# A change to a kernel

A Trainium2 kernel in Tile for eight cores. Each change is traced through the code before it is run; then its result is given, and at the end why.

## The inputs

From the reference program:

~~~python
D_MODEL = 2048
BATCH = 1
SEQ = 1024
DEPTH = 1
CTX_LEN = 256
GRID_W = 64
MIX_WIDTH = D_MODEL
M_WIDTH = MIX_WIDTH // 2
R_WIDTH = MIX_WIDTH - M_WIDTH
M_HEADS = 4
M_DV = M_WIDTH // M_HEADS
M_DQK = M_DV // 2
M_QK = M_HEADS * M_DQK
M_CHUNK = 64
R_BLOCKS = 16
R_BLOCK = R_WIDTH // R_BLOCKS
CONV_W = 4
CONV_PAD = (1, 2)
LRU_C = 8.0
EPS = 1e-6
IN_SIZES = (M_QK, M_QK, M_WIDTH, M_WIDTH, M_WIDTH, 4 * M_HEADS, R_WIDTH, R_WIDTH)
IN_WIDTH = sum(IN_SIZES)
IN_SPLITS = [int(s) for s in np.cumsum(IN_SIZES)[:-1]]
kernel_name = 'hymba_mlstm_rglru_prefix_dit'
_first_inputs = setup_float32
_narrow_inputs = setup_float32
~~~

The reference program's inputs, by name, type and shape, before any split over the cores:

~~~text
x: bfloat16 [1, 1024, 2048]
c: bfloat16 [1, 2048]
ctx: bfloat16 [1, 256, 2048]
c_ctx: bfloat16 [2048]
w_mod: bfloat16 [1, 2048, 6144]
b_mod: bfloat16 [1, 6144]
norm_g: bfloat16 [1, 2048]
w_in: bfloat16 [1, 2048, 6160]
b_gate: bfloat16 [1, 16]
conv_qk_w: bfloat16 [1, 4, 1024]
conv_qk_b: bfloat16 [1, 1024]
m_norm_g: bfloat16 [1, 1024]
conv_r_w: bfloat16 [1, 4, 1024]
conv_r_b: bfloat16 [1, 1024]
w_rg: bfloat16 [1, 2, 2, 16, 64, 64]
b_rg: bfloat16 [1, 2, 2, 1024]
lru_lambda: bfloat16 [1, 2, 1024]
w_out: bfloat16 [1, 2048, 2048]
final_g: bfloat16 [2048]
~~~

## The kernel

This version passes the check below. Parts that the changes do not touch are left out, as marked.

~~~python
from concourse import mybir
import concourse.bass as bass
from concourse.libnrt import PhysicalAddress, get_dma_mask_from_physical, logical_to_physical_core_id
import math
bf = mybir.dt.bfloat16
f32 = mybir.dt.float32
ACT = mybir.ActivationFunctionType
OP = mybir.AluOpType
GROUPS = [list(range(8))]
AXES = ("core_a", "core_b", "hbm")
EPS = 1e-6
def input_shard_spec():
    return {
        "ctx": (None, AXES, None),
        "conv_r_w": (None, None, AXES),
        "conv_r_b": (None, AXES),
        "w_rg": (None, None, None, AXES, None, None),
        "b_rg": (None, None, None, AXES),
        "lru_lambda": (None, None, AXES),
        "m_norm_g": (None, AXES),
    }
def kernel(tc, ins, outs):
    nc = tc.nc
    pid = nc.partition_id()
    head = pid // 2
    half = pid % 2
    V, S, G, T = nc.vector, nc.scalar, nc.gpsimd, nc.tensor
    with (
        tc.sbuf_pool(name="sb", bufs=1) as sb,
        tc.psum_pool(name="ps", bufs=8) as psp,
        tc.tile_pool(name="dr", bufs=1, space=bass.MemoryType.DRAM) as dr,
    ):
        def st(shape, dt=f32, name=None, tag=None, bufs=None):
            kw = {}
            if tag is not None:
                kw["tag"] = tag
            if bufs is not None:
                kw["bufs"] = bufs
            return sb.tile(shape, dt, name=name, **kw)
        def bank(name, dt=f32):
            return psp.tile([128, 512 if dt == f32 else 1024], dt, name=name, tag="b")
        def mm(out, lhsT, rhs, start, stop):
            T.matmul(out, lhsT, rhs, start=start, stop=stop, skip_group_check=True)
        def gate(tile_ap, src):
            G.tensor_copy(out=tile_ap, in_=src)
        onesf = st([128, 128], f32, "onesf")
        G.memset(onesf[:], 1.0)
        identf = st([128, 128], f32, "identf")
        G.affine_select(out=identf[:], in_=onesf[:], pattern=[[-1, 128]], compare_op=OP.is_equal, fill=0.0, base=0, channel_multiplier=1)
        ident = st([128, 128], bf, "ident")
        V.tensor_copy(out=ident[:], in_=identf[:])
        epst = st([128, 1], f32, "epst")
# ... lines 53 to 77 left out
        wrg = st([128, 16, 128], bf, "wrg", tag="wrg")
        def wload(t, c0, off, n=4):
            for i in range(n):
                m = 16 // n
                nc.sync.dma_start(out=t[:, i * m:(i + 1) * m, c0:c0 + 128], in_=win[:, i * m:(i + 1) * m, bass.ds(off, 128)])
# ... lines 83 to 87 left out
        G.affine_select(out=tri[:, 0, :], in_=onesf[:], pattern=[[1, 128]], compare_op=OP.is_ge, fill=0.0, base=0, channel_multiplier=-1)
        G.affine_select(out=tri[:, 1, :], in_=onesf[:], pattern=[[-1, 128]], compare_op=OP.is_ge, fill=0.0, base=0, channel_multiplier=1)
        trib = st([128, 2, 128], bf, "trib")
        G.tensor_copy(out=trib[:], in_=tri[:])
        LKC = math.log(0.25 * 128 ** -0.5)
# ... lines 93 to 95 left out
        S.activation(out=cth[:], in_=cc[:], func=ACT.Tanh, scale=0.5)
        cs = st([128, 16, 2], bf, "cs")
        V.scalar_tensor_tensor(out=cs[:].rearrange("p k v -> p v k"), in0=cth[:], scalar=1.0, in1=cc[:], op0=OP.add, op1=OP.mult)
# ... lines 99 to 105 left out
        V.tensor_copy(out=vta[:], in_=vpa[:, 0:64])
        bmod, ng = vta[:, 0:48], vta[:, 48:64]
        modl = st([128, 4, 2], f32, "modl")
        V.tensor_scalar(out=modl[:], in0=mps[:, 0:8].rearrange("p (g v) -> p g v", v=2), scalar1=0.5, scalar2=None, op0=OP.mult)
# ... lines 110 to 126 left out
        wrgd = st([128, 4, 128], bf, "wrgd")
# ... lines 128 to 135 left out
        fgh = st([128, 1024], bf, "fgh")
        nc.sync.dma_start(out=fgh[:], in_=ins["final_g"][bass.ds(half * 1024, 1024)].partition_broadcast(128))
        with tc.collective(replica_groups=GROUPS, shared_outs=[modg[:]], sems=1) as c:
            (r,) = c.sems
            c.remote_dma_broadcast_einops(modg[:], modl[:], remote_sem=r, repeat="R p g v -> S p R g v")
            c.wait_inc(r, 16, acquire=[modg[:]])
        mg = modg[:].rearrange("p r g v -> p (r g) v")
        s1 = st([128, 16, 2], f32, "s1")
        s2 = st([128, 16, 2], f32, "s2")
        V.tensor_tensor(out=s2[:], in0=mg[:, 0:16, :], in1=bmod[:, 0:16].unsqueeze(2).broadcast_to([128, 16, 2]), op=OP.add)
        V.tensor_tensor(out=s1[:], in0=mg[:, 16:32, :], in1=bmod[:, 16:32].unsqueeze(2).broadcast_to([128, 16, 2]), op=OP.add)
        V.scalar_tensor_tensor(out=s1[:], in0=s1[:], scalar=1.0, in1=ng.unsqueeze(2).broadcast_to([128, 16, 2]), op0=OP.add, op1=OP.mult)
# ... lines 148 to 150 left out
        S.activation(out=ssx[:, 2:3], in_=epst[:], func=ACT.Sqrt)
        S.activation(out=junk2[:], in_=cx[:], func=ACT.Square, accum_out=ssx[0:32, 1:2])
        S.activation(out=ssx[0:32, 3:4], in_=ssx[0:32, 1:2], func=ACT.Sqrt, scale=1.0 / 2048, bias=epst[0:32, :])
        S.activation(out=junk[:, 0:1024], in_=xo[:, 0:1024], func=ACT.Square, accum_out=ssx[:, 0:1])
        V.scalar_tensor_tensor(out=junk[:, 1024:2048], in0=xo[:, 1024:2048], scalar=1.0, in1=xo[:, 1024:2048], op0=OP.mult, op1=OP.mult, accum_out=ssx[:, 4:5])
        V.tensor_tensor(out=ssx[:, 5:6], in0=ssx[:, 0:1], in1=ssx[:, 4:5], op=OP.add)
        S.activation(out=ssx[:, 2:3], in_=ssx[:, 5:6], func=ACT.Sqrt, scale=1.0 / 2048, bias=epst[:])
        V.reciprocal(out=ssx[:, 2:3], in_=ssx[:, 2:3])
        V.reciprocal(out=ssx[0:32, 3:4], in_=ssx[0:32, 3:4])
        xn = st([128, 2048], bf, "xn", tag="xcv")
        cn = st([32, 2048], bf, "cn", tag="a1")
        V.tensor_scalar(out=xn[:], in0=xo[:], scalar1=ssx[:, 2:3], scalar2=None, op0=OP.mult)
        V.tensor_scalar(out=cn[:], in0=cx[:], scalar1=ssx[0:32, 3:4], scalar2=None, op0=OP.mult)
        hxs = [st([128, 4, 160], bf, f"hxs{i}", tag=("tr", "ti", "th", "a2")[i]) for i in range(4)]
        hx = [st([128, 8, 4, 160], bf, f"hx{i}", tag=f"hx{i}") for i in range(4)]
        tcp = bank("tcp", bf)
        for k in range(16):
            T.transpose(tcp[:, k * 32:(k + 1) * 32], cn[:, k * 128:(k + 1) * 128], ident[0:32, 0:32])
        for i in range(4):
            tp = bank(f"tp{i}", bf)
            for kk in range(4):
                k = i * 4 + kk
                T.transpose(tp[:, kk * 128:(kk + 1) * 128], xn[:, k * 128:(k + 1) * 128], ident[:])
            for kk in range(4):
                k = i * 4 + kk
                V.tensor_scalar(out=hxs[i][:, kk, 0:128], in0=tp[:, kk * 128:(kk + 1) * 128], scalar1=s1[:, k, 0:1], scalar2=s2[:, k, 0:1], op0=OP.mult, op1=OP.add)
                S.activation(out=hxs[i][:, kk, 128:160], in_=tcp[:, k * 32:(k + 1) * 32], func=ACT.Identity, scale=s1[:, k, 1:2], bias=s2[:, k, 1:2])
        gate(wqk[0:1, 0:1, 0:1], hxs[3][0:1, 3:4, 0:1])
        wload(wqk, 0, qoff, 2)
        hg = hxs[3][0:1, 3, 0:1]
        gate(vec[32:33, 0:1], hg)
        gate(wv[0:1, 0, 128:129], hg)
        V.tensor_copy(out=wv[:, :, 128:132], in_=wg16[:, :, bass.ds(head, 4, step=4)])
        bgs = st([128, 4], f32, "bgs")
        gate(bgs[0:1, 0:1], hg)
        V.tensor_copy(out=bgs[:], in_=bg16[:, bass.ds(head, 4, step=4)])
        gBs = st([128, 128], bf, "gBs")
        gate(gBs[0:1, 0:1], hg)
        V.tensor_scalar(out=gBs[:], in0=gB[:], scalar1=0.25, scalar2=None, op0=OP.mult)
        with tc.collective(replica_groups=GROUPS, shared_outs=[h[:] for h in hx], sems=4) as c:
            for i in range(4):
                c.remote_dma_broadcast_einops(hx[i][:], hxs[i][:], remote_sem=c.sems[i], repeat="R p k t -> S p R k t")
            for i in range(4):
                c.wait_inc(c.sems[i], 16, acquire=[hx[i][:]])
        hc = [st([128, 4, 8, 32], bf, f"hc{i}") for i in range(4)]
        for i in range(4):
            V.tensor_copy(out=hc[i][:].rearrange("p k r t -> p r k t"), in_=hx[i][:, :, :, 128:160])
        def lat(k, r0, nr):
            return hx[k // 4][:, r0:r0 + nr, k % 4, 0:128]
        def ctxk(k, r0, nr):
            return hc[k // 4][:, k % 4, r0:r0 + nr, :].rearrange("p a b -> p (a b)")
        vps = bank("vps", bf)
        T.transpose(vps[:, 0:64], vec[:], ident[0:64, 0:64])
        vt_ = st([128, 32], f32, "vecT")
        V.tensor_copy(out=vt_[:], in_=vps[:, 0:32])
        cw = {"q": vt_[:, 0:4], "r": vt_[:, 5:9]}
        cb = {"q": vt_[:, 4:5], "r": vt_[:, 9:10]}
        brg = vt_[:, 10:14]
        lam = vt_[:, 14:16]
# ... lines 210 to 215 left out
        V.tensor_scalar(out=hcb[:], in0=cb["q"], scalar1=0.5, scalar2=None, op0=OP.mult)
        hb = st([128, 4], f32, "hb")
        V.tensor_scalar(out=hb[:], in0=brg, scalar1=0.5, scalar2=None, op0=OP.mult)
# ... lines 219 to 236 left out
        for i in range(4):
# ... lines 238 to 240 left out
            S.copy(vt[:, i * 3:i * 3 + m, 0:128], pv[:, :, 0:128])
        def padded(name):
            lt = st([128, 1027], bf, name + "_l", tag="pl", bufs=2)
            ct = st([128, 259], bf, name + "_c", tag="pc", bufs=2)
            for t, n in ((lt, 1027), (ct, 259)):
                G.memset(t[:, 0:1], 0.0)
                G.memset(t[:, n - 2:n], 0.0)
            return lt, ct
        def conv(lt, ct, key):
            for src, s0, o, n in ((ct, 0, 0, 256), (lt, 0, 256, 512), (lt, 512, 768, 512)):
                p = bank(f"cv{key}{o}")
                for j in range(4):
                    mm(p[:, 0:n], dgw[key][:, j, :], src[:, s0 + j:s0 + j + n], start=(j == 0), stop=(j == 3))
                yield p[:, 0:n], o, n
# ... lines 255 to 260 left out
        qkp = [bank(f"qkp{h}") for h in range(3)]
        def pass2(h, k0, k1):
            for k in range(k0, k1):
                if h < 2:
                    mm(qkp[h][:], wqk[:, k, :], lat(k, h * 4, 4), start=(k == 0), stop=(k == 15))
                else:
                    mm(qkp[h][:, 0:256], wqk[:, k, :], ctxk(k, 0, 8), start=(k == 0), stop=(k == 15))
            if k1 == 16:
                if h < 2:
                    S.copy(lt[:, 1 + h * 512:513 + h * 512], qkp[h][:])
                else:
                    S.copy(ct[:, 1:257], qkp[h][:, 0:256])
# ... lines 273 to 275 left out
        V.tensor_copy(out=gfl[:, 20:22], in_=lam)
        V.tensor_copy(out=gi[:, 0, :], in_=ga[:, :, 0])
        V.tensor_copy(out=gi[:, 1, 0:2], in_=ga[:, 1::-1, 2])
        V.tensor_copy(out=gi[:, 1, 2:10], in_=ga[:, 9:1:-1, 2])
        V.tensor_copy(out=gf[:, 0, :], in_=ga[:, :, 1])
        V.tensor_copy(out=gf[:, 1, 0:2], in_=ga[:, 1::-1, 3])
        V.tensor_copy(out=gf[:, 1, 2:10], in_=ga[:, 9:1:-1, 3])
# ... lines 283 to 285 left out
        S.activation(out=e0[:], in_=gfl[:], func=ACT.Abs)
        S.activation(out=e0[:], in_=e0[:], func=ACT.Exp, scale=-1.0)
        S.activation(out=e1[:], in_=e0[:], func=ACT.Ln, bias=1.0)
        V.scalar_tensor_tensor(out=lf[:].rearrange("p a b -> p (a b)"), in0=gfl[:, 0:20], scalar=0.0, in1=e1[:, 0:20], op0=OP.min, op1=OP.subtract)
        sm = st([128, 12], f32, "sm")
        V.tensor_scalar(out=sm[:, 6:8], in0=lam, scalar1=-1.0, scalar2=0.0, op0=OP.mult, op1=OP.max)
        V.tensor_tensor(out=sm[:, 6:8], in0=sm[:, 6:8], in1=e1[:, 20:22], op=OP.add)
        V.tensor_scalar(out=sm[:, 8:10], in0=sm[:, 6:8], scalar1=-4.0, scalar2=None, op0=OP.mult)
        V.tensor_scalar(out=sm[:, 10:12], in0=sm[:, 6:8], scalar1=4.0, scalar2=None, op0=OP.mult)
# ... lines 295 to 301 left out
        V.tensor_copy(out=bt[:], in_=gp[:, 0:40].rearrange("p (x a b) -> p x a b", x=2, a=2))
        at = st([128, 2, 10], f32, "at")
        V.tensor_tensor(out=at[:], in0=gi[:], in1=bt[:, 0], op=OP.subtract)
# ... lines 305 to 308 left out
        A = st([10, 2, 128], f32, "A")
        V.tensor_tensor_scan(out=A[:, 0, :], data0=gp2[0:10, 0:128], data1=onesf[0:10, :], initial=-3.0e38, op0=OP.max, op1=OP.mult)
        V.tensor_tensor_scan(out=A[:, 1, ::-1], data0=gp2[0:10, 255:127:-1], data1=onesf[0:10, :], initial=-3.0e38, op0=OP.max, op1=OP.mult)
        dg = st([10, 2, 10], f32, "dg")
        V.tensor_scalar(out=dg[:, 0, :], in0=identf[0:10, 0:10], scalar1=A[:, 0, 127:128], scalar2=None, op0=OP.mult)
        V.tensor_scalar(out=dg[:, 1, :], in0=identf[0:10, 0:10], scalar1=A[:, 1, 0:1], scalar2=None, op0=OP.mult)
# ... lines 315 to 320 left out
        V.tensor_copy(out=al[:, 0], in_=gp3[:, 0:20].rearrange("p (a b) -> p a b", a=2))
        V.tensor_copy(out=al[:, 1], in_=gp3[:, 32:52].rearrange("p (a b) -> p a b", a=2))
        mp = st([128, 2, 11], f32, "mp")
        V.memset(mp[:, :, 0:1], 0.0)
        for d in range(2):
            V.tensor_tensor_scan(out=mp[:, d, 1:11], data0=al[:, 0, d, :], data1=bt[:, 1, d, :], initial=0.0, op0=OP.max, op1=OP.add)
        mpv = mp[:, :, 0:10]
        ex = st([128, 4, 2, 10], f32, "ex")
        mx = st([128, 2, 2, 10], f32, "mx")
        V.tensor_tensor(out=mx[:, 0], in0=mpv, in1=al[:, 1], op=OP.max)
        V.tensor_tensor(out=mx[:, 1], in0=mpv, in1=al[:, 0], op=OP.max)
        V.tensor_tensor(out=ex[:, 0], in0=mpv, in1=mx[:, 0], op=OP.subtract)
        V.scalar_tensor_tensor(out=ex[:, 1], in0=bt[:, 0], scalar=-1.0, in1=mx[:, 0], op0=OP.mult, op1=OP.subtract)
        V.scalar_tensor_tensor(out=ex[:, 2], in0=at[:], scalar=LKC, in1=mx[:, 1], op0=OP.add, op1=OP.subtract)
        V.tensor_tensor(out=ex[:, 3], in0=mpv, in1=mx[:, 1], op=OP.subtract)
        S.activation(out=ex[:], in_=ex[:], func=ACT.Exp)
        inter, enm, wgt, dec = (ex[:, i] for i in range(4))
        qx = st([128, 2, 10], f32, "qx")
        V.tensor_tensor(out=qx[:], in0=mpv, in1=at[:], op=OP.max)
        scr = dr.tile([10, 2, 128], f32, name="scr")
        nc.sync.dma_start(out=scr[:], in_=A[:])
        AB = st([128, 8, 2, 128], f32, "AB", tag="t8a")
        nc.sync.dma_start(out=AB[:], in_=scr[2:10].partition_broadcast(128))
        pass2(1, 6, 16)
        acc = st([128, 1280], bf, "qkacc", tag="qkacc")
        tt = st([128, 1280], bf, "qkt", tag="xo")
        for p, o, n in conv(lt, ct, "q"):
            V.tensor_scalar(out=acc[:, o:o + n], in0=p, scalar1=cb["q"], scalar2=None, op0=OP.add)
            S.activation(out=tt[:, o:o + n], in_=p, func=ACT.Tanh, scale=0.5, bias=hcb[:])
        qkl = st([128, 1280], bf, "qkl", tag="qb")
        V.scalar_tensor_tensor(out=qkl[:], in0=tt[:], scalar=1.0, in1=acc[:], op0=OP.add, op1=OP.mult)
        xcv = st([128, 1280], f32, "xcv", tag="xcv")
        for p, o, n in conv(xl, xc_, "r"):
            V.tensor_scalar(out=xcv[:, o:o + n], in0=p, scalar1=cb["r"], scalar2=None, op0=OP.add)
        xcb = st([128, 1280], bf, "xcb", tag="xcb")
        G.tensor_copy(out=xcb[:], in_=xcv[:])
        qkx = st([128, 2, 1280], bf, "qkx")
        with tc.collective(replica_groups=GROUPS, shared_outs=[qkx[:]], sems=2) as c:
            passed = c.remote_sem_update_broadcast(c.sems[1]).ins
            for arm in tc.SwitchCoreId([mybir.EngineType.Pool], n=128):
                rank = arm.logical % 8
                def phys(r):
                    return logical_to_physical_core_id(arm.logical - rank + r, arm.node_id_4, trn_type="TRN2")
                for r in (rank ^ 1, rank):
                    pa = PhysicalAddress.from_phys(phys(r), node_id=arm.node_id_4)
                    mask = get_dma_mask_from_physical(phys(rank), phys(r))
                    assert bin(mask).count("1") == 16
                    c.remote_dma(qkx[:, rank % 2, :], qkl[:], remote_sem=c.sems[0], pid=pa.pnc, routing_id=pa.rid, dma_engine_mask=mask)
            c.wait_inc(c.sems[0], 32, acquire=[qkx[:]], expected_ns=3000)
            c.wait_inc(c.sems[1], passed.remote_sem_inc(), acquire=[qkx[:]])
        qb, kb = qkx[:, 0, :], qkx[:, 1, :]
        xo2 = st([128, 2, 1024], bf, "xo2", tag="xo")
        for t in range(2):
            for j in range(8):
                nc.sync.dma_start(out=xo2[j * 16:(j + 1) * 16, t, :], in_=xv[bass.ds(head * 16 + t * 8 + j, 1), :, bass.ds(half * 1024, 1024)].rearrange("a r d -> (a r) d"))
        wo = [st([128, 4, 1024], bf, f"wo{i}", tag=f"wo{i}") for i in range(4)]
        for i in range(4):
            gate(wo[i][0:1, 0:1, 0:1], AB[0:1, 0, 0:1, 0:1])
            nc.sync.dma_start(out=wo[i][:], in_=wov[:, i * 4:(i + 1) * 4, bass.ds(half * 1024, 1024)])
        E = st([128, 2, 8, 128], bf, "E", tag="wxr")
        args = []
        for d in range(2):
            arg = st([128, 8, 128], f32, f"arg{d}", tag="t8b")
            args.append(arg)
            for j in range(8):
                V.tensor_scalar(out=arg[:, j, :], in0=AB[:, j, d, :], scalar1=qx[:, d, j + 2:j + 3], scalar2=at[:, d, j + 2:j + 3], op0=OP.max, op1=OP.subtract)
            S.activation(out=E[:, d], in_=arg[:], func=ACT.Exp, scale=-1.0, bias=lkc[:])
            V.tensor_tensor(out=E[:, d], in0=E[:, d], in1=trib[:, d].unsqueeze(1).broadcast_to([128, 8, 128]), op=OP.mult)
        w2 = st([128, 2, 1280], bf, "w2", tag="w2")
        aa, gg2, hs = [], [], []
        for d in range(2):
            rp = [bank(f"rp{d}{i}") for i in range(3)]
            ip = [bank(f"ip{d}{i}") for i in range(3)]
            tr = st([128, 1280], bf, f"tr{d}", tag="tr")
            ti = st([128, 1280], bf, f"ti{d}", tag="ti")
            for i in range(3):
                n0, n = i * 512, (512 if i < 2 else 256)
                mm(rp[i][:, 0:n], wrgd[:, d * 2, :], xcb[:, n0:n0 + n], start=True, stop=True)
                mm(ip[i][:, 0:n], wrgd[:, d * 2 + 1, :], xcb[:, n0:n0 + n], start=True, stop=True)
                S.activation(out=tr[:, n0:n0 + n], in_=rp[i][:, 0:n], func=ACT.Tanh, scale=0.5, bias=hb[:, d * 2:d * 2 + 1])
                S.activation(out=ti[:, n0:n0 + n], in_=ip[i][:, 0:n], func=ACT.Tanh, scale=0.5, bias=hb[:, d * 2 + 1:d * 2 + 2])
            c1, c1n = sm[:, 8 + d:9 + d], sm[:, 10 + d:11 + d]
            a = st([128, 1280], f32, f"a{d}", tag=f"a{d}" if d else "a")
            th = st([128, 1280], bf, f"th{d}", tag="th")
            S.activation(out=a[:], in_=tr[:], func=ACT.Exp, scale=c1, bias=c1)
            S.activation(out=th[:], in_=tr[:], func=ACT.Tanh, scale=c1n, bias=c1n)
            a2 = st([128, 1280], bf, f"a2{d}", tag="a2")
            G.tensor_tensor(out=a2[:], in0=a[:], in1=a[:], op=OP.mult)
            V.scalar_tensor_tensor(out=w2[:, d], in0=a2[:], scalar=1.0, in1=th[:], op0=OP.add, op1=OP.mult)
            g = st([128, 1280], bf, f"g{d}", tag=f"g{d}" if d else "g")
            V.scalar_tensor_tensor(out=g[:], in0=ti[:], scalar=1.0, in1=xcv[:], op0=OP.add, op1=OP.mult)
            aa.append(a)
            gg2.append(g)
        kT = st([128, 10, 128], bf, "kT", tag="wk")
        for i in range(2):
            kp = bank(f"kT{i}", bf)
            for n in range(5):
                T.transpose(kp[:, n * 128:(n + 1) * 128], kb[:, (i * 5 + n) * 128:(i * 5 + n + 1) * 128], ident[:])
            S.copy(kT[:, i * 5:(i + 1) * 5, :], kp[:, 0:640].rearrange("p (a b) -> p a b", b=128))
# ... lines 420 to 422 left out
        for d in range(2):
            for j in range(9):
                V.tensor_scalar(out=Vw[d][:, j, :], in0=vt[:, nat[d][j], :], scalar1=wgt[:, d, j:j + 1], scalar2=None, op0=OP.mult)
        P = st([128, 2, 8, 128], bf, "P", tag="t8b")
        for i in range(2):
            sp = bank(f"sp{i}")
            for c in range(4):
                n = 2 + i * 4 + c
                mm(sp[:, c * 128:(c + 1) * 128], kb[:, n * 128:(n + 1) * 128], qb[:, n * 128:(n + 1) * 128], start=(c == 0), stop=True)
            spv = sp[:].rearrange("p (a b) -> p a b", b=128)
            V.tensor_tensor(out=P[:, 0, i * 4:(i + 1) * 4, :], in0=spv, in1=E[:, 0, i * 4:(i + 1) * 4, :], op=OP.mult)
            e1v = E[:, 1, 7 - i * 4::-1, :] if i else E[:, 1, 7:3:-1, :]
            V.tensor_tensor(out=P[:, 1, i * 4:(i + 1) * 4, :], in0=spv, in1=e1v, op=OP.mult)
        tot = st([128, 2, 8, 129], f32, "tot", tag="t8a")
        Cs = st([128, 2, 2, 129], f32, "Cs")
        Cb = st([128, 2, 8, 129], bf, "Cb", tag="wv")
        for b3 in range(3):
            ups = []
            for d in range(2):
                up = bank(f"up{d}{b3}")
                for x3 in range(3):
                    j = b3 * 3 + x3
                    mm(up[:, x3 * 129:(x3 + 1) * 129], kT[:, nat[d][j], :], Vw[d][:, j, :], start=(x3 == 0), stop=True)
                ups.append(up)
            for x3 in range(3):
                j = b3 * 3 + x3
                for d in range(2):
                    u = ups[d][:, x3 * 129:(x3 + 1) * 129]
                    if j == 0:
                        V.tensor_copy(out=Cs[:, 0, d, :], in_=u)
                    else:
                        V.scalar_tensor_tensor(out=Cs[:, j % 2, d, :], in0=Cs[:, 1 - j % 2, d, :], scalar=dec[:, d, j:j + 1], in1=u, op0=OP.mult, op1=OP.add)
                if j >= 1:
                    S.copy(Cb[:, :, j - 1, :], Cs[:, j % 2])
        Gt = st([128, 8, 128], bf, "Gt")
        for c2 in range(4):
            p = bank(f"ozp{c2}")
            for cc2 in range(2):
                for k in range(16):
                    mm(p[:, cc2 * 256:(cc2 + 1) * 256], lat(k, c2 * 2 + cc2, 1).rearrange("p a b -> p (a b)"), woz[:, k, :], start=(cc2 == 0 and k == 0), stop=(k == 15))
            pv = p[:].rearrange("p (a x b) -> p a x b", a=2, x=2)
            toz = st([128, 2, 2, 128], bf, f"toz{c2}", tag="toz")
            S.activation(out=toz[:], in_=pv, func=ACT.Tanh, scale=0.5)
            gg = st([128, 2, 128], bf, f"gg{c2}", tag="gg", bufs=2)
            V.scalar_tensor_tensor(out=gg[:], in0=toz[:, :, 1, :], scalar=1.0, in1=pv[:, :, 1, :], op0=OP.add, op1=OP.mult)
            V.scalar_tensor_tensor(out=gg[:], in0=toz[:, :, 0, :], scalar=1.0, in1=gg[:], op0=OP.add, op1=OP.mult)
            G.tensor_tensor(out=Gt[:, c2 * 2:c2 * 2 + 2, :], in0=gg[:], in1=gBs[:].unsqueeze(1).broadcast_to([128, 2, 128]), op=OP.mult)
        for d in range(2):
            for b3 in range(3):
                m = 3 if b3 < 2 else 2
                ia, ie = bank(f"ia{d}{b3}"), bank(f"ie{d}{b3}")
                for x3 in range(m):
                    c = b3 * 3 + x3
                    n = c + 2
                    j = n if d == 0 else 11 - n
                    mm(ia[:, x3 * 129:(x3 + 1) * 129], P[:, d, c, :], vt[:, n, :], start=(x3 == 0), stop=True)
                    mm(ie[:, x3 * 129:(x3 + 1) * 129], qb[:, n * 128:(n + 1) * 128], Cb[:, d, j - 2, :], start=(x3 == 0), stop=True)
                for x3 in range(m):
                    c = b3 * 3 + x3
                    n = c + 2
                    j = n if d == 0 else 11 - n
                    S.activation(out=tot[:, d, c, :], in_=ie[:, x3 * 129:(x3 + 1) * 129], func=ACT.Copy, scale=inter[:, d, j:j + 1])
                V.tensor_tensor(out=tot[:, d, b3 * 3:b3 * 3 + m, :], in0=tot[:, d, b3 * 3:b3 * 3 + m, :], in1=ia[:, 0:m * 129].rearrange("p (a b) -> p a b", b=129), op=OP.add)
        den = st([128, 2, 8], f32, "den")
        S.activation(out=den[:], in_=tot[:, :, :, 128], func=ACT.Abs)
        V.tensor_tensor(out=den[:, 0], in0=den[:, 0], in1=enm[:, 0, 2:10], op=OP.max)
        V.tensor_tensor(out=den[:, 1], in0=den[:, 1], in1=enm[:, 1, 9:1:-1], op=OP.max)
        V.reciprocal(out=den[:], in_=den[:])
        hh = tot[:, 0, :, 0:128]
        ssl = st([128, 8], f32, "ssl")
        hjunk = st([128, 128], bf, "hjunk")
        ym = [st([128, 4, 2, 128], bf, f"ym{t}", tag=f"ym{t}") for t in range(2)]
        for c in [0, 2, 4, 6, 1, 3, 5, 7]:
            V.tensor_scalar(out=hh[:, c, :], in0=hh[:, c, :], scalar1=den[:, 0, c:c + 1], scalar2=None, op0=OP.mult)
            V.scalar_tensor_tensor(out=hh[:, c, :], in0=tot[:, 1, c, 0:128], scalar=den[:, 1, c:c + 1], in1=hh[:, c, :], op0=OP.mult, op1=OP.add)
            S.activation(out=hjunk[:], in_=hh[:, c, :], func=ACT.Square, accum_out=ssl[:, c:c + 1])
        ss2 = st([128, 4, 2, 2], f32, "ss2")
        for x in range(2):
            V.tensor_copy(out=ss2[:, :, x, :], in_=ssl[:].rearrange("p (g t) -> p g t", t=2))
        for t in range(2):
            V.tensor_tensor(out=ym[t][:, :, 0, :], in0=hh[:, t::2, :], in1=Gt[:, t::2, :], op=OP.mult)
            V.tensor_copy(out=ym[t][:, :, 1, :], in_=ym[t][:, :, 0, :])
        ymR = [st([128, 8, 128], bf, f"ymR{t}", tag=("qkacc", "qb")[t]) for t in range(2)]
        ssR = st([128, 8, 2], f32, "ssR")
        with tc.collective(replica_groups=GROUPS, shared_outs=[z[:] for z in (*ymR, ssR)], sems=3) as c:
            c.remote_dma_broadcast_einops(ssR[:], ss2[:].rearrange("p g x t -> p (g x) t"), remote_sem=c.sems[2], rearrange="R p S t -> S p R t")
            for t in range(2):
                c.remote_dma_broadcast_einops(ymR[t][:], ym[t][:].rearrange("p g x f -> p (g x) f"), remote_sem=c.sems[t], rearrange="R p S f -> S p R f")
            c.wait_inc(c.sems[2], 16, acquire=[ssR[:]])
            for t in range(2):
                c.wait_inc(c.sems[t], 16, acquire=[ymR[t][:]])
        wmg = st([128, 16, 256], bf, "wmg", tag="woz")
        nc.sync.dma_start(out=wmg[:], in_=wmv[:, :, bass.ds(pid * 256 + 4096, 256)])
        csr = st([128, 16, 128], bf, "csr", tag="wk")
        G.tensor_copy(out=csr[:], in_=cs[:, :, 0:1].broadcast_to([128, 16, 128]))
        gtp = bank("gtp")
        for k in range(16):
            mm(gtp[:, 0:256], csr[:, k, :], wmg[:, k, :], start=(k == 0), stop=(k == 15))
        gtl = st([128, 256], bf, "gtl")
        V.scalar_tensor_tensor(out=gtl[:], in0=gtp[:, 0:256], scalar=0.5, in1=bgt[:], op0=OP.mult, op1=OP.add)
        gtB = st([128, 8, 256], bf, "gtB", tag="woz")
        with tc.collective(replica_groups=GROUPS, shared_outs=[gtB[:]], sems=1) as c:
            (r,) = c.sems
            c.remote_dma_broadcast_einops(gtB[:], gtl[:], remote_sem=r, repeat="R p f -> S p R f")
            c.wait_inc(r, 16, acquire=[gtB[:]])
        S.activation(out=w2[:], in_=w2[:], func=ACT.Sqrt, scale=0.25)
        for d in range(2):
# ... lines 530 to 534 left out
            else:
                h = st([128, 1280], f32, "h1", tag="xcv")
                V.tensor_tensor_scan(out=h[:, 255::-1], data0=a[:, 255::-1], data1=g[:, 255::-1], initial=0.0, op0=OP.mult, op1=OP.add)
                V.tensor_tensor_scan(out=h[:, 1279:255:-1], data0=a[:, 1279:255:-1], data1=g[:, 1279:255:-1], initial=h[:, 0:1], op0=OP.mult, op1=OP.add)
        G.tensor_tensor(out=h0[:, 256:1280], in0=h0[:, 256:1280], in1=h[:, 256:1280], op=OP.add)
        yr = st([128, 4, 2, 256], bf, "yr", tag="wk")
        hv = h0[:, 256:1280].rearrange("p (r w) -> p w r", w=64)
        for h in range(2):
            p = bank(f"rgp{h}")
            for k in range(16):
                mm(p[:], wrg[:, k, :], lat(k, h * 4, 4), start=(k == 0), stop=(k == 15))
            trg = st([128, 512], bf, f"trg{h}", tag="trg")
            S.activation(out=trg[:], in_=p[:], func=ACT.Tanh, scale=0.5)
            if h == 1:
                pre = st([128, 1], f32, "pre")
                S.activation(out=pre[:], in_=trg[:, 0:1], func=ACT.Sqrt, scale=0.0, bias=epst[:])
            t1 = st([128, 512], f32, f"t1{h}", tag="g")
            V.scalar_tensor_tensor(out=t1[:], in0=trg[:], scalar=1.0, in1=p[:], op0=OP.add, op1=OP.mult)
# ... lines 553 to 555 left out
            G.tensor_copy(out=yr[:, h * 2:(h + 1) * 2, 1, :], in_=yr[:, h * 2:(h + 1) * 2, 0, :])
        yrR = st([128, 8, 256], bf, "yrR", tag="wv")
        with tc.collective(replica_groups=GROUPS, shared_outs=[yrR[:]], sems=1) as c:
            (r,) = c.sems
            c.remote_dma_broadcast_einops(yrR[:], yr[:].rearrange("p g h f -> p (g h) f"), remote_sem=r, rearrange="R p S f -> S p R f")
            c.wait_inc(r, 16, acquire=[yrR[:]])
        opb = [[bank(f"op{t}{n}") for n in range(2)] for t in range(2)]
        ssg = [st([128, 8], f32, f"ssg{t}") for t in range(2)]
        zz = [[st([128, 8, 512], bf, f"zz{t}{n}", tag=f"hx{t * 2 + n}") for n in range(2)] for t in range(2)]
        ov = outs[0][0].rearrange("(r w) d -> r w d", w=64)
        with tc.collective(replica_groups=GROUPS, shared_outs=[z[:] for z in (*ssg, *zz[0], *zz[1])], sems=6) as c:
            rh = st([128, 2, 4], f32, "rh")
            sv = ssR[:].rearrange("p (h x) t -> p t h x", x=2)
            V.tensor_tensor(out=rh[:], in0=sv[:, :, :, 0], in1=sv[:, :, :, 1], op=OP.add)
            rhf = rh[:].rearrange("p t h -> p (t h)")
            V.tensor_scalar(out=rhf, in0=rhf, scalar1=1.0 / 256, scalar2=EPS, op0=OP.mult, op1=OP.add)
            S.activation(out=rhf, in_=rhf, func=ACT.Sqrt)
            V.reciprocal(out=rhf, in_=rhf)
            junk = st([128, 1024], bf, "junk3", tag="t8b")
            fs = st([128, 2, 6], f32, "fs")
            zl = st([128, 2, 2, 512], bf, "zl", tag="wk")
            for t in range(2):
                ymS = st([128, 8, 128], bf, f"ymS{t}", tag=f"ym{t}")
                for h in range(4):
                    V.tensor_scalar(out=ymS[:, h * 2:h * 2 + 2, :], in0=ymR[t][:, h * 2:h * 2 + 2, :], scalar1=rh[:, t, h:h + 1], scalar2=None, op0=OP.mult)
                yp = bank(f"yp{t}", bf)
                for i in range(8):
                    T.transpose(yp[:, i * 128:(i + 1) * 128], ymS[:, i, :], ident[:])
                ymT = st([128, 8, 128], bf, f"ymT{t}", tag=("wxr", "wrg")[t])
                V.tensor_copy(out=ymT[:, 0:4, :], in_=yp[:, 0:512].rearrange("p (a b) -> p a b", b=128))
                S.copy(ymT[:, 4:8, :], yp[:, 512:1024].rearrange("p (a b) -> p a b", b=128))
                for n in range(2):
                    for i in range(8):
                        mm(opb[t][n][:], ymT[:, i, :], wo[i // 4][:, i % 4, n * 512:(n + 1) * 512], start=(i == 0), stop=False)
            gtv = gtB[:].rearrange("p a b -> p (a b)")
            for t in range(2):
                x1s = []
                for n in range(2):
                    for i in range(8):
                        mm(opb[t][n][:], yrR[:, i, t * 128:(t + 1) * 128], wo[2 + i // 4][:, i % 4, n * 512:(n + 1) * 512], start=False, stop=(i == 7))
                    sl = slice(n * 512, (n + 1) * 512)
                    x1 = st([128, 512], f32, f"x1{t}{n}", tag=("xcv", "a1", "w2", "xcv")[t * 2 + n])
                    x1s.append(x1)
                    V.tensor_tensor(out=x1[:], in0=opb[t][n][:], in1=gtv[:, bass.ds(half * 1024 + n * 512, 512)], op=OP.mult)
                    V.tensor_tensor(out=x1[:], in0=x1[:], in1=xo2[:, t, sl], op=OP.add)
                    S.activation(out=junk[:, sl], in_=x1[:], func=ACT.Square, accum_out=fs[:, t, n:n + 1])
                V.tensor_tensor(out=fs[:, t, 2:3], in0=fs[:, t, 0:1], in1=fs[:, t, 1:2], op=OP.add)
                c.remote_dma_broadcast_einops(ssg[t][:], fs[:, t, 2:3], remote_sem=c.sems[t], repeat="R p f -> S p (R f)")
                c.wait_inc(c.sems[t], 16, acquire=[ssg[t][:]])
                V.tensor_tensor(out=fs[:, t, 3:4], in0=ssg[t][:, bass.ds(head * 2, 1)], in1=ssg[t][:, bass.ds(head * 2 + 1, 1)], op=OP.add)
                S.activation(out=fs[:, t, 4:5], in_=fs[:, t, 3:4], func=ACT.Sqrt, scale=1.0 / 2048, bias=epst[:])
                V.reciprocal(out=fs[:, t, 5:6], in_=fs[:, t, 4:5])
                for n in range(2):
                    sl = slice(n * 512, (n + 1) * 512)
                    V.scalar_tensor_tensor(out=zl[:, t, n, :], in0=x1s[n][:], scalar=fs[:, t, 5:6], in1=fgh[:, sl], op0=OP.mult, op1=OP.mult)
                for arm in tc.SwitchCoreId([mybir.EngineType.Pool], n=128):
                    rank = arm.logical % 8
                    def phys(r):
                        return logical_to_physical_core_id(arm.logical - rank + r, arm.node_id_4, trn_type="TRN2")
                    pa = PhysicalAddress.from_phys(phys(0), node_id=arm.node_id_4)
                    masks = [get_dma_mask_from_physical(phys(r), phys(0)) for r in range(8)]
                    for n in range(2):
                        c.remote_dma(zz[t][n][:, rank, :], zl[:, t, n, :], remote_sem=c.sems[2 + t * 2 + n], pid=pa.pnc, routing_id=pa.rid, dma_engine_mask=masks[rank])
                    if rank == 0:
                        for n in range(2):
                            c.wait_inc(c.sems[2 + t * 2 + n], sum(bin(m).count("1") for m in masks), acquire=[zz[t][n][:]])
        with tc.If(pid == 0):
            for t in range(2):
                for n in range(2):
                    for j in range(8):
                        (nc.sync if j % 2 else nc.scalar).dma_start(
                            out=ov[:, t * 8 + j::16].rearrange("r g (x n f) -> r g x n f", x=2, n=2)[:, :, :, n],
                            in_=zz[t][n][j * 16:(j + 1) * 16].rearrange("p (g x) f -> p g x f", x=2))
~~~

## The check

Each version is built for the chip and then run in the instruction-level simulator with its race detector on. The run must end, and the outputs must be finite and agree with the reference within bounds. A version can fail by a data race, a semaphore race, a deadlock, NaN or inf, wrong values, a read of memory that it has not written, or a refusal by the build. The simulator fills memory that was never written with NaN and refuses most reads of bytes that still belong to an earlier tile. Tile gives a tile its slot at its first write; tiles of one tag take their slots in the order in which the code first writes them, while other ready work may be reordered; a deadlock over slots is found when the kernel is built.

## Change 1, to the kernel above

~~~diff
--- before.py
+++ after.py
@@ -178,6 +178,8 @@
         gate(wqk[0:1, 0:1, 0:1], hxs[3][0:1, 3:4, 0:1])
         wload(wqk, 0, qoff, 2)
         hg = hxs[3][0:1, 3, 0:1]
+        pre0 = st([128, 1], f32, "pre0")
+        S.activation(out=pre0[:], in_=hxs[3][:, 3, 128:129], func=ACT.Exp, scale=0.0)
         gate(vec[32:33, 0:1], hg)
         gate(wv[0:1, 0, 128:129], hg)
         V.tensor_copy(out=wv[:, :, 128:132], in_=wg16[:, :, bass.ds(head, 4, step=4)])
@@ -344,14 +346,14 @@
         pass2(1, 6, 16)
         acc = st([128, 1280], bf, "qkacc", tag="qkacc")
         tt = st([128, 1280], bf, "qkt", tag="xo")
+        qkl = st([128, 1280], bf, "qkl", tag="qb")
         for p, o, n in conv(lt, ct, "q"):
             V.tensor_scalar(out=acc[:, o:o + n], in0=p, scalar1=cb["q"], scalar2=None, op0=OP.add)
             S.activation(out=tt[:, o:o + n], in_=p, func=ACT.Tanh, scale=0.5, bias=hcb[:])
-        qkl = st([128, 1280], bf, "qkl", tag="qb")
-        V.scalar_tensor_tensor(out=qkl[:], in0=tt[:], scalar=1.0, in1=acc[:], op0=OP.add, op1=OP.mult)
+            V.scalar_tensor_tensor(out=qkl[:, o:o + n], in0=tt[:, o:o + n], scalar=1.0, in1=acc[:, o:o + n], op0=OP.add, op1=OP.mult)
         xcv = st([128, 1280], f32, "xcv", tag="xcv")
         for p, o, n in conv(xl, xc_, "r"):
-            V.tensor_scalar(out=xcv[:, o:o + n], in0=p, scalar1=cb["r"], scalar2=None, op0=OP.add)
+            S.activation(out=xcv[:, o:o + n], in_=p, func=ACT.Identity, bias=cb["r"])
         xcb = st([128, 1280], bf, "xcb", tag="xcb")
         G.tensor_copy(out=xcb[:], in_=xcv[:])
         qkx = st([128, 2, 1280], bf, "qkx")
@@ -380,37 +382,12 @@
         E = st([128, 2, 8, 128], bf, "E", tag="wxr")
         args = []
         for d in range(2):
-            arg = st([128, 8, 128], f32, f"arg{d}", tag="t8b")
+            arg = st([128, 8, 128], f32, f"arg{d}", tag=("t8b", "a1")[d])
             args.append(arg)
             for j in range(8):
-                V.tensor_scalar(out=arg[:, j, :], in0=AB[:, j, d, :], scalar1=qx[:, d, j + 2:j + 3], scalar2=at[:, d, j + 2:j + 3], op0=OP.max, op1=OP.subtract)
+                (V, G)[d].tensor_scalar(out=arg[:, j, :], in0=AB[:, j, d, :], scalar1=qx[:, d, j + 2:j + 3], scalar2=at[:, d, j + 2:j + 3], op0=OP.max, op1=OP.subtract)
             S.activation(out=E[:, d], in_=arg[:], func=ACT.Exp, scale=-1.0, bias=lkc[:])
-            V.tensor_tensor(out=E[:, d], in0=E[:, d], in1=trib[:, d].unsqueeze(1).broadcast_to([128, 8, 128]), op=OP.mult)
-        w2 = st([128, 2, 1280], bf, "w2", tag="w2")
-        aa, gg2, hs = [], [], []
-        for d in range(2):
-            rp = [bank(f"rp{d}{i}") for i in range(3)]
-            ip = [bank(f"ip{d}{i}") for i in range(3)]
-            tr = st([128, 1280], bf, f"tr{d}", tag="tr")
-            ti = st([128, 1280], bf, f"ti{d}", tag="ti")
-            for i in range(3):
-                n0, n = i * 512, (512 if i < 2 else 256)
-                mm(rp[i][:, 0:n], wrgd[:, d * 2, :], xcb[:, n0:n0 + n], start=True, stop=True)
-                mm(ip[i][:, 0:n], wrgd[:, d * 2 + 1, :], xcb[:, n0:n0 + n], start=True, stop=True)
-                S.activation(out=tr[:, n0:n0 + n], in_=rp[i][:, 0:n], func=ACT.Tanh, scale=0.5, bias=hb[:, d * 2:d * 2 + 1])
-                S.activation(out=ti[:, n0:n0 + n], in_=ip[i][:, 0:n], func=ACT.Tanh, scale=0.5, bias=hb[:, d * 2 + 1:d * 2 + 2])
-            c1, c1n = sm[:, 8 + d:9 + d], sm[:, 10 + d:11 + d]
-            a = st([128, 1280], f32, f"a{d}", tag=f"a{d}" if d else "a")
-            th = st([128, 1280], bf, f"th{d}", tag="th")
-            S.activation(out=a[:], in_=tr[:], func=ACT.Exp, scale=c1, bias=c1)
-            S.activation(out=th[:], in_=tr[:], func=ACT.Tanh, scale=c1n, bias=c1n)
-            a2 = st([128, 1280], bf, f"a2{d}", tag="a2")
-            G.tensor_tensor(out=a2[:], in0=a[:], in1=a[:], op=OP.mult)
-            V.scalar_tensor_tensor(out=w2[:, d], in0=a2[:], scalar=1.0, in1=th[:], op0=OP.add, op1=OP.mult)
-            g = st([128, 1280], bf, f"g{d}", tag=f"g{d}" if d else "g")
-            V.scalar_tensor_tensor(out=g[:], in0=ti[:], scalar=1.0, in1=xcv[:], op0=OP.add, op1=OP.mult)
-            aa.append(a)
-            gg2.append(g)
+            (V, G)[d].tensor_tensor(out=E[:, d], in0=E[:, d], in1=trib[:, d].unsqueeze(1).broadcast_to([128, 8, 128]), op=OP.mult)
         kT = st([128, 10, 128], bf, "kT", tag="wk")
         for i in range(2):
             kp = bank(f"kT{i}", bf)
@@ -455,7 +432,7 @@
                 if j >= 1:
                     S.copy(Cb[:, :, j - 1, :], Cs[:, j % 2])
         Gt = st([128, 8, 128], bf, "Gt")
-        for c2 in range(4):
+        def oz_chunk(c2):
             p = bank(f"ozp{c2}")
             for cc2 in range(2):
                 for k in range(16):
@@ -467,6 +444,35 @@
             V.scalar_tensor_tensor(out=gg[:], in0=toz[:, :, 1, :], scalar=1.0, in1=pv[:, :, 1, :], op0=OP.add, op1=OP.mult)
             V.scalar_tensor_tensor(out=gg[:], in0=toz[:, :, 0, :], scalar=1.0, in1=gg[:], op0=OP.add, op1=OP.mult)
             G.tensor_tensor(out=Gt[:, c2 * 2:c2 * 2 + 2, :], in0=gg[:], in1=gBs[:].unsqueeze(1).broadcast_to([128, 2, 128]), op=OP.mult)
+        w2 = st([128, 2, 1280], bf, "w2", tag="w2")
+        aa, gg2, hs = [], [], []
+        for d in range(2):
+            rp = [bank(f"rp{d}{i}") for i in range(3)]
+            ip = [bank(f"ip{d}{i}") for i in range(3)]
+            tr = st([128, 1280], bf, f"tr{d}", tag="tr")
+            ti = st([128, 1280], bf, f"ti{d}", tag="ti")
+            for i in range(3):
+                n0, n = i * 512, (512 if i < 2 else 256)
+                mm(rp[i][:, 0:n], wrgd[:, d * 2, :], xcb[:, n0:n0 + n], start=True, stop=True)
+                mm(ip[i][:, 0:n], wrgd[:, d * 2 + 1, :], xcb[:, n0:n0 + n], start=True, stop=True)
+                S.activation(out=tr[:, n0:n0 + n], in_=rp[i][:, 0:n], func=ACT.Tanh, scale=0.5, bias=hb[:, d * 2:d * 2 + 1])
+                S.activation(out=ti[:, n0:n0 + n], in_=ip[i][:, 0:n], func=ACT.Tanh, scale=0.5, bias=hb[:, d * 2 + 1:d * 2 + 2])
+            c1, c1n = sm[:, 8 + d:9 + d], sm[:, 10 + d:11 + d]
+            a = st([128, 1280], f32, f"a{d}", tag=f"a{d}" if d else "a")
+            th = st([128, 1280], bf, f"th{d}", tag="th")
+            S.activation(out=a[:], in_=tr[:], func=ACT.Exp, scale=c1, bias=c1)
+            S.activation(out=th[:], in_=tr[:], func=ACT.Tanh, scale=c1n, bias=c1n)
+            a2 = st([128, 1280], bf, f"a2{d}", tag="a2")
+            G.tensor_tensor(out=a2[:], in0=a[:], in1=a[:], op=OP.mult)
+            V.scalar_tensor_tensor(out=w2[:, d], in0=a2[:], scalar=1.0, in1=th[:], op0=OP.add, op1=OP.mult)
+            g = st([128, 1280], bf, f"g{d}", tag=f"g{d}" if d else "g")
+            V.tensor_scalar(out=ti[:], in0=ti[:], scalar1=1.0, scalar2=None, op0=OP.add)
+            V.tensor_tensor(out=g[:], in0=ti[:], in1=xcb[:], op=OP.mult)
+            oz_chunk(d)
+            aa.append(a)
+            gg2.append(g)
+        oz_chunk(2)
+        oz_chunk(3)
         for d in range(2):
             for b3 in range(3):
                 m = 3 if b3 < 2 else 2
@@ -492,8 +498,11 @@
         ssl = st([128, 8], f32, "ssl")
         hjunk = st([128, 128], bf, "hjunk")
         ym = [st([128, 4, 2, 128], bf, f"ym{t}", tag=f"ym{t}") for t in range(2)]
-        for c in [0, 2, 4, 6, 1, 3, 5, 7]:
-            V.tensor_scalar(out=hh[:, c, :], in0=hh[:, c, :], scalar1=den[:, 0, c:c + 1], scalar2=None, op0=OP.mult)
+        for c in range(8):
+            if c % 2:
+                S.activation(out=hh[:, c, :], in_=hh[:, c, :], func=ACT.Copy, scale=den[:, 0, c:c + 1])
+            else:
+                V.tensor_scalar(out=hh[:, c, :], in0=hh[:, c, :], scalar1=den[:, 0, c:c + 1], scalar2=None, op0=OP.mult)
             V.scalar_tensor_tensor(out=hh[:, c, :], in0=tot[:, 1, c, 0:128], scalar=den[:, 1, c:c + 1], in1=hh[:, c, :], op0=OP.mult, op1=OP.add)
             S.activation(out=hjunk[:], in_=hh[:, c, :], func=ACT.Square, accum_out=ssl[:, c:c + 1])
         ss2 = st([128, 4, 2, 2], f32, "ss2")
@@ -560,10 +569,9 @@
             c.remote_dma_broadcast_einops(yrR[:], yr[:].rearrange("p g h f -> p (g h) f"), remote_sem=r, rearrange="R p S f -> S p R f")
             c.wait_inc(r, 16, acquire=[yrR[:]])
         opb = [[bank(f"op{t}{n}") for n in range(2)] for t in range(2)]
-        ssg = [st([128, 8], f32, f"ssg{t}") for t in range(2)]
-        zz = [[st([128, 8, 512], bf, f"zz{t}{n}", tag=f"hx{t * 2 + n}") for n in range(2)] for t in range(2)]
+        zz = [[st([128, 4, 1026], bf, f"zz{t}{q}", tag=f"hx{t * 2 + q}") for q in range(2)] for t in range(2)]
         ov = outs[0][0].rearrange("(r w) d -> r w d", w=64)
-        with tc.collective(replica_groups=GROUPS, shared_outs=[z[:] for z in (*ssg, *zz[0], *zz[1])], sems=6) as c:
+        with tc.collective(replica_groups=GROUPS, shared_outs=[z[:] for z in (*zz[0], *zz[1])], sems=4) as c:
             rh = st([128, 2, 4], f32, "rh")
             sv = ssR[:].rearrange("p (h x) t -> p t h x", x=2)
             V.tensor_tensor(out=rh[:], in0=sv[:, :, :, 0], in1=sv[:, :, :, 1], op=OP.add)
@@ -572,8 +580,8 @@
             S.activation(out=rhf, in_=rhf, func=ACT.Sqrt)
             V.reciprocal(out=rhf, in_=rhf)
             junk = st([128, 1024], bf, "junk3", tag="t8b")
-            fs = st([128, 2, 6], f32, "fs")
-            zl = st([128, 2, 2, 512], bf, "zl", tag="wk")
+            gtv = gtB[:].rearrange("p a b -> p (a b)")
+            ymTs = []
             for t in range(2):
                 ymS = st([128, 8, 128], bf, f"ymS{t}", tag=f"ym{t}")
                 for h in range(4):
@@ -584,30 +592,43 @@
                 ymT = st([128, 8, 128], bf, f"ymT{t}", tag=("wxr", "wrg")[t])
                 V.tensor_copy(out=ymT[:, 0:4, :], in_=yp[:, 0:512].rearrange("p (a b) -> p a b", b=128))
                 S.copy(ymT[:, 4:8, :], yp[:, 512:1024].rearrange("p (a b) -> p a b", b=128))
+                ymTs.append(ymT)
+            for t in range(2):
+                for part in range(2):
+                    for n in range(2):
+                        for i in range(8):
+                            l = yrR[:, i, t * 128:(t + 1) * 128] if part else ymTs[t][:, i, :]
+                            mm(opb[t][n][:], l, wo[part * 2 + i // 4][:, i % 4, n * 512:(n + 1) * 512], start=(part == 0 and i == 0), stop=(part == 1 and i == 7))
+            rs = st([128, 2, 3, 4], f32, "rs")
+            rq = st([128, 2, 8], f32, "rq")
+            def finish(t):
+                with tc.If(pid == 0):
+                    for q in range(2):
+                        V.tensor_tensor(out=rq[:, t, q * 4:q * 4 + 4], in0=zz[t][q][:, :, 1024], in1=zz[t][q][:, :, 1025], op=OP.add)
+                    V.tensor_tensor(out=rs[:, t, 0], in0=rq[:, t, 0::2], in1=rq[:, t, 1::2], op=OP.add)
+                    S.activation(out=rs[:, t, 1], in_=rs[:, t, 0], func=ACT.Sqrt, scale=1.0 / 2048, bias=epst[:])
+                    V.reciprocal(out=rs[:, t, 2], in_=rs[:, t, 1])
+                    for g in range(4):
+                        for x in range(2):
+                            pc = zz[t][g // 2][:, g % 2 * 2 + x, 0:1024]
+                            V.tensor_scalar(out=pc, in0=pc, scalar1=rs[:, t, 2, g:g + 1], scalar2=None, op0=OP.mult)
+                            (nc.sync if x else nc.scalar).dma_start(
+                                out=ov[:, g * 16 + t * 8:g * 16 + t * 8 + 8, x * 1024:(x + 1) * 1024].rearrange("r j d -> j r d"), in_=pc)
+            fs = st([128, 2, 3], f32, "fs")
+            for t in range(2):
+                if t == 1:
+                    finish(0)
+                zl = st([128, 1026], bf, f"zl{t}", tag=("wk", "xcb")[t])
                 for n in range(2):
-                    for i in range(8):
-                        mm(opb[t][n][:], ymT[:, i, :], wo[i // 4][:, i % 4, n * 512:(n + 1) * 512], start=(i == 0), stop=False)
-            gtv = gtB[:].rearrange("p a b -> p (a b)")
-            for t in range(2):
-                x1s = []
-                for n in range(2):
-                    for i in range(8):
-                        mm(opb[t][n][:], yrR[:, i, t * 128:(t + 1) * 128], wo[2 + i // 4][:, i % 4, n * 512:(n + 1) * 512], start=False, stop=(i == 7))
                     sl = slice(n * 512, (n + 1) * 512)
                     x1 = st([128, 512], f32, f"x1{t}{n}", tag=("xcv", "a1", "w2", "xcv")[t * 2 + n])
-                    x1s.append(x1)
                     V.tensor_tensor(out=x1[:], in0=opb[t][n][:], in1=gtv[:, bass.ds(half * 1024 + n * 512, 512)], op=OP.mult)
                     V.tensor_tensor(out=x1[:], in0=x1[:], in1=xo2[:, t, sl], op=OP.add)
                     S.activation(out=junk[:, sl], in_=x1[:], func=ACT.Square, accum_out=fs[:, t, n:n + 1])
+                    V.tensor_tensor(out=zl[:, sl], in0=x1[:], in1=fgh[:, sl], op=OP.mult)
                 V.tensor_tensor(out=fs[:, t, 2:3], in0=fs[:, t, 0:1], in1=fs[:, t, 1:2], op=OP.add)
-                c.remote_dma_broadcast_einops(ssg[t][:], fs[:, t, 2:3], remote_sem=c.sems[t], repeat="R p f -> S p (R f)")
-                c.wait_inc(c.sems[t], 16, acquire=[ssg[t][:]])
-                V.tensor_tensor(out=fs[:, t, 3:4], in0=ssg[t][:, bass.ds(head * 2, 1)], in1=ssg[t][:, bass.ds(head * 2 + 1, 1)], op=OP.add)
-                S.activation(out=fs[:, t, 4:5], in_=fs[:, t, 3:4], func=ACT.Sqrt, scale=1.0 / 2048, bias=epst[:])
-                V.reciprocal(out=fs[:, t, 5:6], in_=fs[:, t, 4:5])
-                for n in range(2):
-                    sl = slice(n * 512, (n + 1) * 512)
-                    V.scalar_tensor_tensor(out=zl[:, t, n, :], in0=x1s[n][:], scalar=fs[:, t, 5:6], in1=fgh[:, sl], op0=OP.mult, op1=OP.mult)
+                V.tensor_copy(out=zl[:, 1024:1025], in_=fs[:, t, 2:3])
+                V.tensor_tensor(out=zl[:, 1025:1026], in0=fs[:, t, 2:3], in1=zl[:, 1024:1025], op=OP.subtract)
                 for arm in tc.SwitchCoreId([mybir.EngineType.Pool], n=128):
                     rank = arm.logical % 8
                     def phys(r):
@@ -615,14 +636,9 @@
                     pa = PhysicalAddress.from_phys(phys(0), node_id=arm.node_id_4)
                     masks = [get_dma_mask_from_physical(phys(r), phys(0)) for r in range(8)]
                     for n in range(2):
-                        c.remote_dma(zz[t][n][:, rank, :], zl[:, t, n, :], remote_sem=c.sems[2 + t * 2 + n], pid=pa.pnc, routing_id=pa.rid, dma_engine_mask=masks[rank])
+                        sl = slice(n * 512, n * 512 + 512 + 2 * n)
+                        c.remote_dma(zz[t][rank // 4][:, rank % 4, sl], zl[:, sl], remote_sem=c.sems[t * 2 + rank // 4], pid=pa.pnc, routing_id=pa.rid, dma_engine_mask=masks[rank])
                     if rank == 0:
-                        for n in range(2):
-                            c.wait_inc(c.sems[2 + t * 2 + n], sum(bin(m).count("1") for m in masks), acquire=[zz[t][n][:]])
-        with tc.If(pid == 0):
-            for t in range(2):
-                for n in range(2):
-                    for j in range(8):
-                        (nc.sync if j % 2 else nc.scalar).dma_start(
-                            out=ov[:, t * 8 + j::16].rearrange("r g (x n f) -> r g x n f", x=2, n=2)[:, :, :, n],
-                            in_=zz[t][n][j * 16:(j + 1) * 16].rearrange("p (g x) f -> p g x f", x=2))
+                        for q in range(2):
+                            c.wait_inc(c.sems[t * 2 + q], 2 * sum(bin(m).count("1") for m in masks[q * 4:q * 4 + 4]), acquire=[zz[t][q][:]])
+            finish(1)
~~~

### Trace

1. The hunks, in order.
- `pre0` [128,1] f32 is new. It is an Exp with scale 0.0 over `hxs[3][:, 3, 128:129]`.
- `qkl` (tag "qb") is written per conv piece. `xcv` moves from VectorE to ScalarE Identity with a bias.
- `arg1` takes tag "a1", and its ops plus the E[:,1] mask go to GpSimd. The gate loop (w2, rp/ip, tr, ti, a, th, a2, g) leaves this place.
- `oz_chunk(c2)` becomes a function. The gate loop returns after the Cs loop, with `g` made from `xcb`.
- Odd c of `hh` are scaled on ScalarE, in order 0..7.
- `ssg` goes. `zz` becomes [128,4,1026] bf in hx tags, with 4 semaphores instead of 6.
- `ymTs` and reordered `opb` matmuls come in. `finish(t)`, `rs`, `rq` and `zl{t}` (tags "wk", "xcb") are new.
- Remote sends use `sems[t*2 + rank//4]`. The final DMAs move inside the collective.

2. `pre0`: column 128 of `hxs[3][:,3]` is written by `S.activation(out=hxs[i][:, kk, 128:160]...` with i=3, kk=3, earlier in the code. The input is finite, so exp(0)=1. Nothing printed reads `pre0`.

3. `qkl`: the pieces are 0:256, 256:768 and 768:1280, together all 1280. Each reads `tt` and `acc` over the range just written. The DMA of `qkl[:]` follows all three. Does `xcv` still get its bias? `cb["r"]` is `vt_[:, 9:10]`, f32 [128,1], and the Trainium skill gives ScalarE an affine with a per-partition bias and PSUM reads. The same value results.

4. `arg1`: 8·128·4 = 4096 bytes in tag "a1". That slot also holds `a1` at 1280·4 = 5120, so it does not grow. Printed first writes on the tag run cn, arg1, a1, x101. cn is last read by the transposes, arg1 by the Exp into E[:,1], before a1's Exp write in code order. GpSimd operands AB, qx, at, E and trib are all in SBUF, so the PSUM ban does not bite. P's tag "t8b" now follows arg0 only.

5. Moved gate loop: do its reads outlive a slot? It reads `wrgd`, `xcb`, `hb` and `sm`. `xcb` has tag "xcb"; the next printed tile there is `zl1`, near the end. `xcv` is now read only by the GpSimd copy into `xcb`, and `h1` takes that slot later. The Vw allocations (lines 420 to 422) are left out and cannot be judged. `tot` in "t8a" follows AB, whose readers are arg0, arg1 and the wo gates, all earlier. `w2` is fully written for d=0,1 before its Sqrt.

6. PSUM in the moved loop: `bank` only names tiles. First writes for d=0 are rp00, ip00, rp01, ip01, rp02, ip02, then ozp0. That is seven tiles, each read by ScalarE or VectorE work that waits on no later bank; with 8 slots there is no cycle. For d=1 the same six recur, then ozp1, then ozp2 and ozp3. `toz` and `gg` are read within their own chunk, so the chunks can rotate. Gt pairs 0:2, 2:4, 4:6 and 6:8 are all written before `ym` reads them. woz's successor `wmg` still follows in code.

7. `g`: ti becomes ti+1 in bf16, then times bf16 `xcb`. Previously the factors were the same with f32 `xcv`. The result was already stored as bf16; two additional roundings near 2^-9 are of the same scale as existing bf16 steps, so this gives noise rather than a wrong formula.

8. `hh`: for c=0 VectorE scales, for c=1 ScalarE does `ACT.Copy` with scale `den[:, 0, 1:2]`, for c=7 ScalarE again. The following VectorE op reads that `hh[:, c]`; the dependency crosses engines and Tile tracks it. All ssl columns are filled.

9. `opb`: for each t, part 0 runs n=0 then n=1, each i=0..7, and part 1 repeats with yrR. Start comes only at part 0, i=0; stop at part 1, i=7. Each opb tile is a whole bank, so one group's start clears no other group's bits. wo index is 0,1 for part 0 and 2,3 for part 1, as before. Two yp and four opb banks fit in eight.

10. `zl`: columns 0:512 and 512:1024 get x1·fgh; 1024 gets bf16(ss), 1025 gets the remainder ss − bf16(ss), and `rq` adds them in f32. This restores about 16 bits of the sum. All 1026 columns are written before sending. `zl0` in "wk" follows `yr`, whose reader is the earlier broadcast; `zl1` follows the `xcb` readers. Sizes 2052 against printed tiles of 4096 and 2560 bytes.

11. Sends: n=0 gives 0:512, n=1 gives 512:1026, so all columns land. Rank 0 → zz[t][0] slot 0, sem t·2; rank 5 → zz[t][1] slot 1, sem t·2+1; rank 7 → slot 3. `zz` is 4·1026·2 = 8208 bytes against hx's 10240. Each semaphore receives two DMAs from four ranks, and the wait is `2 * sum(...masks[q*4:q*4+4])`. Can another increment meet it? Indices 0..3 are separate for (t,q), and only the full total passes, so partial completion counts cannot release it.

12. `finish(0)`: it stands after the t=0 arm, whose rank-0 wait acquires both zz[0] halves. It is guarded by `pid == 0`, so other cores do not read unwritten zz. Could core 0 block the rest? Its peers' t=0 sends need only earlier collectives and ready zz slots; core 0's t=1 sends come after, and only core 0 waits for them. No cycle appears. The removed ssg wait ordered only ssg reads, now gone.

13. Values in `finish`: rq entry q·4+s is the rank, and 0::2 plus 1::2 gives four heads. For g=3, x=1: zz[t][1], slot 3, rank 7, columns 1024:2048, correct. Scaling by 1/sqrt(ss/2048+eps) after fgh commutes, with one additional bf16 rounding. `rs` and `rq` are written before read.

14. Output DMA: out is [8,16,1024] (j,r,d), in is [128,1024]. Partition p = j·16+r, per the xo2 loads `xo2[j * 16:(j + 1) * 16...`, so element orders agree and counts are both 131072. Is the unequal rank accepted? No printed line shows a refusal, and the SBUF side keeps partitions in dim 0. j and r cannot merge in DRAM, since r steps 64 rows. Ranges g·16+t·8 .. +8 cover all 64 w exactly once. This remains the least settled point.

15. No fault follows from the printed lines. The riskiest new access is the in-place scaling of remotely written zz inside the collective; `c.wait_inc(c.sems[t * 2 + q], 2 * sum(...), acquire=[zz[t][q][:]])` closes it. The residual doubt is the builder on the [8,16,1024] store and the omitted tags. The forecast is a pass.

Verdict before the run: it passes the check (chance of passing: 70 in 100).

### Result

The version passed the check.

## Why change 1 passed

A near version produced NaN or inf:

~~~text
concourse.bass_interp.WorkerFailure: Worker process crashed during simulation: 1 (exit code 1), 2 (exit code 1), 3 (exit code 1), 4 (exit code 1), 5 (exit code 1), 6 (exit code 1), 7 (exit code 1)
Worker 1 raised bass_rust.NonfiniteError: zl0_1788 has 1 nan elements, 0.0015199416342412452%
(The other workers' errors are in this exception's `raised`, and on stderr.)
~~~

From that version to this one:

~~~diff
--- before.py
+++ after.py
@@ -601,8 +601,10 @@
                             mm(opb[t][n][:], l, wo[part * 2 + i // 4][:, i % 4, n * 512:(n + 1) * 512], start=(part == 0 and i == 0), stop=(part == 1 and i == 7))
             rs = st([128, 2, 3, 4], f32, "rs")
+            rq = st([128, 2, 8], f32, "rq")
             def finish(t):
                 with tc.If(pid == 0):
                     for q in range(2):
-                        V.tensor_tensor(out=rs[:, t, 0, q * 2:q * 2 + 2], in0=zz[t][q][:, 0::2, 1024:1026].bitcast(f32).rearrange("p g o -> p (g o)"), in1=zz[t][q][:, 1::2, 1024:1026].bitcast(f32).rearrange("p g o -> p (g o)"), op=OP.add)
+                        V.tensor_tensor(out=rq[:, t, q * 4:q * 4 + 4], in0=zz[t][q][:, :, 1024], in1=zz[t][q][:, :, 1025], op=OP.add)
+                    V.tensor_tensor(out=rs[:, t, 0], in0=rq[:, t, 0::2], in1=rq[:, t, 1::2], op=OP.add)
                     S.activation(out=rs[:, t, 1], in_=rs[:, t, 0], func=ACT.Sqrt, scale=1.0 / 2048, bias=epst[:])
                     V.reciprocal(out=rs[:, t, 2], in_=rs[:, t, 1])
@@ -613,5 +615,5 @@
                             (nc.sync if x else nc.scalar).dma_start(
                                 out=ov[:, g * 16 + t * 8:g * 16 + t * 8 + 8, x * 1024:(x + 1) * 1024].rearrange("r j d -> j r d"), in_=pc)
-            fs = st([128, 2, 2], f32, "fs")
+            fs = st([128, 2, 3], f32, "fs")
             for t in range(2):
                 if t == 1:
@@ -625,5 +627,7 @@
                     S.activation(out=junk[:, sl], in_=x1[:], func=ACT.Square, accum_out=fs[:, t, n:n + 1])
                     V.tensor_tensor(out=zl[:, sl], in0=x1[:], in1=fgh[:, sl], op=OP.mult)
-                V.tensor_tensor(out=zl[:, 1024:1026].bitcast(f32), in0=fs[:, t, 0:1], in1=fs[:, t, 1:2], op=OP.add)
+                V.tensor_tensor(out=fs[:, t, 2:3], in0=fs[:, t, 0:1], in1=fs[:, t, 1:2], op=OP.add)
+                V.tensor_copy(out=zl[:, 1024:1025], in_=fs[:, t, 2:3])
+                V.tensor_tensor(out=zl[:, 1025:1026], in0=fs[:, t, 2:3], in1=zl[:, 1024:1025], op=OP.subtract)
                 for arm in tc.SwitchCoreId([mybir.EngineType.Pool], n=128):
                     rank = arm.logical % 8
~~~

The easiest place to break was carrying the f32 sum of squares inside the bf16 tile `zl`. The near version wrote it with `zl[:, 1024:1026].bitcast(f32)`, so columns 1024 and 1025 held the two halves of an f32 word. The tile's dtype is bf16. A half whose eight exponent bits are all ones, with a nonzero mantissa, reads as NaN; the arbitrary low half of a finite f32 can look like that.

The message fits: 1 element at 0.0015199416 % means 65,792 elements, which is 128 × 514. That is the size of `zl[:, sl]` for n=1, columns 512 to 1026. The failing read is therefore likely that send; the message names the tile but no instruction.

This version writes two real bf16 numbers: `V.tensor_copy(out=zl[:, 1024:1025], in_=fs[:, t, 2:3])`, then the remainder by `op=OP.subtract`. Both are finite unless the sum lies so close to the f32 maximum that rounding to bf16 overflows, and `rq` adds them in f32.

The deciding rule, that a finite f32 stored as raw halves is tested as bf16, is not worded in the message; it follows from the message's element count, which counts two-byte columns, and from the repair, which leaves the sum itself unchanged. On the chip a plain DMA copies bytes, so the near version's send would probably be harmless there (not run).

The reads of `zz` are held by `acquire=[zz[t][q][:]]`.

The trace in hindsight. The forecast was right. 

Step 10 came nearest the cause: it describes columns 1024 and 1025 as a rounded sum plus a remainder, all written before sending. It treats this as a matter of precision and never asks what raw f32 halves would do in a bf16 tile. Step 15 instead ranks the in-place scaling of `zz` as riskiest.

Step 14 left the unequal-rank store open; the pass settles that the build takes it. Step 5 could not judge the left-out Vw lines, and step 12 took readiness of the `zz` slots on core 0 without a printed line. The passing simulator run found no fault in either.

To carry over. When an f32 value is packed into a bf16 tile and the send reads it as bf16, check that each bf16 element is a finite number, not only that the bytes survive.
